# A change to a kernel

A Trainium2 kernel in Tile. Each change is traced through the code before it is run; then its result is given, and at the end why.

## The inputs

From the reference program:

~~~python
D_MODEL = 1024
BATCH = 1
SEQ = 1024
DEPTH = 1
CTX_LEN = 256
GRID_W = 64
EPS = 1e-6
SSD_EXPAND = 2
D_INNER = SSD_EXPAND * D_MODEL
HEAD_DIM = 64
N_HEADS = D_INNER // HEAD_DIM
N_GROUPS = 8
HEADS_PER_GROUP = N_HEADS // N_GROUPS
D_STATE = 128
D_CONV = 5
CHUNK = 128
DT_MIN = 1e-3
DT_MAX = 1e-1
GS = N_GROUPS * D_STATE
CONV_DIM = D_INNER + 2 * GS
FFT_WIDTH = D_MODEL
FFT_GROUPS = 8
FFT_GROUP_DIM = FFT_WIDTH // FFT_GROUPS
N_BRANCH = 2
DT_START = CONV_DIM
Z_START = DT_START + 2 * N_HEADS
FFT_START = Z_START + D_INNER
GATE_START = FFT_START + FFT_WIDTH
IN_WIDTH = GATE_START + N_BRANCH * D_MODEL
SSD_IN_WIDTH = Z_START
D_FF = 256 * ((8 * D_MODEL + 3 * 256 - 1) // (3 * 256))
kernel_name = 'hybrid_ssd_fourier_dit_block'
_first_inputs = setup_inputs
_narrow_inputs = setup_inputs
~~~

The reference program's inputs, by name, type and shape:

~~~text
x: float32 [1, 1024, 1024]
c: float32 [1, 1024]
ctx: float32 [1, 256, 1024]
c_ctx: float32 [1024]
w_ada: float32 [1, 1024, 6144]
b_ada: float32 [1, 6144]
norm1_g: float32 [1, 1024]
w_in: float32 [1, 1024, 9280]
conv_w: float32 [1, 5, 4096]
conv_b: float32 [1, 4096]
dt_bias: float32 [1, 2, 32]
a_log: float32 [1, 2, 32]
d_skip: float32 [1, 32]
ssd_norm_g: float32 [1, 2048]
w_ssd_out: float32 [1, 2048, 1024]
w_fft_out: float32 [1, 1024, 1024]
w_o: float32 [1, 1024, 1024]
norm2_g: float32 [1, 1024]
w_ffn_in: float32 [1, 1024, 5632]
w_ffn_out: float32 [1, 2816, 1024]
final_g: float32 [1024]
~~~

## The kernel

This version passes the check below. Parts that the changes do not touch are left out, as marked.

~~~python
import math
from contextlib import ExitStack
import numpy as np
import concourse.bass as bass
import concourse.tile as tile
from concourse import mybir
F32 = mybir.dt.float32
F32R = mybir.dt.float32r
AF = mybir.ActivationFunctionType
ALU = mybir.AluOpType
PSUM = bass.MemoryType.PSUM
P = 128
D = 1024
KT = D // P
L = 1024
LC = 256
NT = L // P
NTA = (L + LC) // P
NG = 8
HPG = 4
# ... lines 21 to 33 left out
def tables():
# ... lines 35 to 50 left out
    def stage_c(blk, sign):
# ... lines 52 to 56 left out
        for j, (r, c) in enumerate(outs):
# ... lines 58 to 68 left out
    tri_f = np.triu(np.ones((128, 128)))
    tri_b = np.tril(np.ones((128, 128)))
    e127 = np.zeros((128, 128))
    e127[127] = 1
    e0 = np.zeros((128, 128))
    e0[0] = 1
    c32 = lambda a: np.ascontiguousarray(a.astype(np.float32))
    return dict(
        t_four=c32(np.concatenate([stage_a, stage_b, cp0, cp1, cq0, cq1], axis=1)),
        t_misc=c32(np.concatenate([np.eye(128), tri_f, tri_b, e127, e0, np.ones((128, 128))], axis=1)),
    )
def layout(x, c, ctx, c_ctx, w_ada, b_ada, norm1_g, w_in, conv_w, conv_b, dt_bias, a_log,
# ... lines 81 to 86 left out
    out["xN"] = cc(x[0].reshape(NT, P, D))
# ... lines 88 to 92 left out
    out["rows"] = cc(np.concatenate([dt_bias[0].reshape(-1), a_log[0].reshape(-1), d_skip[0].reshape(-1)])[None, :])
# ... lines 94 to 103 left out
    out["wgate"] = kblk(wi[:, 7232:], P).reshape(16, P, 1024)
# ... lines 105 to 110 left out
    sel = [wf[:, k1], wf[:, neg[k1]], wf[:, k3], wf[:, neg[k3]]]
    sel = [s.reshape(4, P, 8, P).transpose(2, 1, 0, 3).reshape(8, P, 512) for s in sel]
    out["wfft"] = cc(np.stack([np.concatenate([sel[0], sel[2]], axis=2),
                               np.concatenate([sel[1], sel[3]], axis=2)], axis=1))
# ... lines 115 to 124 left out
def _build(nc, tc, h, o, hook, stop, es):
# ... lines 126 to 133 left out
    s_x = [scratch(f"s_x{g}", [P, 2, NTA, P]) for g in range(NG)]
    s_bt = [scratch(f"s_bt{g}", [P, NTA, P]) for g in range(NG)]
    s_bT = [scratch(f"s_bT{g}", [P, L]) for g in range(NG)]
    s_cT = [scratch(f"s_cT{g}", [P, L]) for g in range(NG)]
    s_a = scratch("s_a", [NG, NT, 2, HPG, P])
    s_gate = [scratch(f"s_gate{j}", [P, L]) for j in range(16)]
    s_y = [scratch(f"s_y{j}", [P, L]) for j in range(16)]
    s_u = [scratch(f"s_u{j}", [P, NT, 256]) for j in range(4)]
    s_xn = [scratch(f"s_xn{j}", [P, D]) for j in range(NT)]
    s_s = [scratch(f"s_s{j}", [P, L]) for j in range(NFF)]
    s_g = [scratch(f"s_g{j}", [1, D]) for j in range(2)]
    s_dt = scratch("s_dt", [64, 1280])
    s_q = scratch("s_q", [8, P, 512])
    s_ca = [scratch(f"s_ca{i}", [NFF // 2, P, 512]) for i in range(4)]
    s_cw = [scratch(f"s_cw{i}", [NFF // 2, P, 512]) for i in range(4)]
    const = es.enter_context(pool("const"))
    misc = const.tile([P, 6, P], F32, name="misc")
    nc.sync.dma_start(out=misc, in_=h["t_misc"].rearrange("p (a b) -> p a b", b=P))
    ident, tri_f, tri_b, e127, e0, ones = [misc[:, i, :] for i in range(6)]
    vecs = const.tile([P, NV], F32, name="vecs")
    nc.sync.dma_start(out=vecs, in_=h["vecs"])
    nhalf = const.tile([P, 16], F32, name="nhalf")
    nc.vector.memset(nhalf, -0.5)
    onec = const.tile([P, 1], F32, name="onec")
    nc.vector.memset(onec, 1.0 / D)
    ada = const.tile([P, 16, 2], F32, name="ada")
    sc1 = const.tile([P, 2, KT], F32, name="sc1")
    sv = const.tile([P, 2, KT], F32, name="sv")
    ada2 = const.tile([P, 16], F32, name="ada2")
    sc2 = const.tile([P, 8], F32, name="sc2")
# ... lines 164 to 170 stand in the diff
        return wsplit(raw, cols)
    def wsplit(raw, cols=1024, eng=None):
        hi = wp.tile([P, 1024], F32R, name="whi", bufs=NHL)
        lo = wp.tile([P, 1024], F32R, name="wlo", bufs=NHL)
        nc.scalar.copy(out=hi[:, :cols], in_=raw[:, :cols])
        (eng or nc.gpsimd).tensor_tensor(out=lo[:, :cols], in0=raw[:, :cols], in1=hi[:, :cols].bitcast(F32), op=ALU.subtract)
        return hi, lo
    def mm3(ps, a, b, start, stop):
        nc.tensor.matmul(ps, lhsT=a[0], rhs=b[0], start=start, stop=False)
        nc.tensor.matmul(ps, lhsT=a[0], rhs=b[1], start=False, stop=False)
        nc.tensor.matmul(ps, lhsT=a[1], rhs=b[0], start=False, stop=stop)
    def mm3m(dsts, a, start, stop):
        for i, j in ((0, 0), (0, 1), (1, 0)):
            for ps, b in dsts:
                nc.tensor.matmul(ps, lhsT=a[i], rhs=b[j], start=start and (i, j) == (0, 0),
                                 stop=stop and (i, j) == (1, 0))
    hstack, hstack_t, right = ExitStack(), ExitStack(), ExitStack()
    hpool = hstack.enter_context(pool("hpool", "left"))
    h_hi = [hpool.tile([P, L], F32R, name=f"hhi{k}") for k in range(KT)]
    h_lo = [hpool.tile([P, L], F32R, name=f"hlo{k}") for k in range(KT)]
    dpool = right.enter_context(pool("dpool", "right"))
# ... lines 192 to 199 stand in the diff
    hcpool = phA.enter_context(pool("hcpool", "right"))
    hc_hi = [hcpool.tile([P, LC], F32R, name=f"hchi{k}") for k in range(KT)]
    hc_lo = [hcpool.tile([P, LC], F32R, name=f"hclo{k}") for k in range(KT)]
    ppm = phA.enter_context(pool("ppm", "left", space=PSUM))
    def in_ps():
        return ppm.tile([P, 512], F32, name="mm", bufs=3)
    def in_k(pss, w, k, ctx):
        sl = slice(k * P, k * P + P)
        dst = [(pss[0], (h_hi[k][:, 0:512], h_lo[k][:, 0:512])), (pss[1], (h_hi[k][:, 512:], h_lo[k][:, 512:]))]
        if ctx:
            dst.append((pss[2][:, :LC], (hc_hi[k], hc_lo[k])))
        mm3m(dst, (w[0][:, sl], w[1][:, sl]), k == 0, k == KT - 1)
    with pool("p0", "right") as p0, pool("pp0", "left", space=PSUM) as pp0:
        svt = p0.tile([P, 2 * KT], F32, name="svt")
        nc.vector.tensor_scalar(out=svt, in0=vecs[:, 0:16], scalar1=0.5, scalar2=None, op0=ALU.mult)
        th = p0.tile([P, 16], F32, name="th")
        nc.scalar.activation(out=th, in_=svt, func=AF.Tanh)
        nc.vector.scalar_tensor_tensor(out=sv.rearrange("p a b -> p (a b)"), in0=th, scalar=1.0, in1=svt,
                                       op0=ALU.add, op1=ALU.mult)
        xt = [p0.tile([P, L], F32, name=f"xt{k}") for k in range(KT)]
        ct = p0.tile([P, KT, LC], F32, name="ct")
        wa = {}
        def ada_load(hf, k):
            w = wa[(hf, k)] = p0.tile([P, 2, 512], F32, name="wa", bufs=5)
            nc.sync.dma_start(out=w, in_=h["wada1"][hf, k].rearrange("p (a b) -> p a b", a=2))
        def ada_k(hf, k):
            if (hf, k) not in wa:
                ada_load(hf, k)
            w = wa.pop((hf, k))
# ... lines 229 to 237 left out
        def sumsq(src, n, name):
            acc = p0.tile([P, n], F32, name=name)
            for k in range(KT):
                sq = acc if k == 0 else p0.tile([P, L], F32, name="sq", bufs=2)[:, :n]
                nc.scalar.activation(out=sq, in_=src(k), func=AF.Square)
                if k:
                    nc.vector.tensor_tensor(out=acc, in0=acc, in1=sq, op=ALU.add)
            return acc
# ... lines 246 to 254 left out
        def rstd_bcast(rs, t0, nt):
            dg = p0.tile([P, L], F32, name="sq", bufs=2)[:, :512].rearrange("p (a b) -> p a b", b=P)
            for t in range(nt):
                nc.vector.tensor_scalar(out=dg[:, t, :], in0=ident, scalar1=rs[:, t0 + t:t0 + t + 1], scalar2=None, op0=ALU.mult)
# ... lines 259 to 261 left out
        def ada_end(hf):
            gr = p0.tile([2, 2, 512], F32, name="gr", bufs=1)
            tp = pp0.tile([P, 512], F32, name="gtr", tag="cps", bufs=1)
            for s in (1, 0):
                nc.scalar.copy(out=gr[:, s, :], in_=gv[hf][1 - s][:2, :])
            for s in (1, 0):
                for q in range(4):
                    nc.tensor.transpose(tp[:, (4 * s + q) * 2:(4 * s + q) * 2 + 2], gr[:, s, q * P:q * P + P], ident[:2, :2])
            for s in (1, 0):
                c0 = 8 * s + 4 * hf
                nc.vector.tensor_tensor(out=ada[:, c0:c0 + 4, :], in0=tp[:, 8 * s:8 * s + 8].rearrange("p (a b) -> p a b", b=2),
                                        in1=vecs[:, V_BA + c0:V_BA + c0 + 4, None].to_broadcast([P, 4, 2]), op=ALU.add)
            ks = slice(4 * hf, 4 * hf + 4)
            nc.vector.scalar_tensor_tensor(out=sc1[:, :, ks], in0=ada[:, 8 + 4 * hf:12 + 4 * hf, :].rearrange("p k b -> p b k"), scalar=1.0,
                                           in1=vecs[:, None, V_N1 + 4 * hf:V_N1 + 4 * hf + 4].to_broadcast([P, 2, 4]),
# ... lines 277 to 281 left out
        def modulated(k):
            sc, sh = sc1[:, 0, k:k + 1], ada[:, k, 0:1]
            if k < 4:
                nc.vector.tensor_scalar(out=xt[k], in0=xt[k], scalar1=sc, scalar2=sh, op0=ALU.mult, op1=ALU.add)
                nc.scalar.copy(out=h_hi[k], in_=xt[k])
# ... lines 287 to 294 left out
            nc.scalar.activation(out=cm, in_=cm, func=AF.Identity, scale=sc1[:, 1, k:k + 1], bias=ada[:, k, 1:2])
            nc.scalar.copy(out=hc_hi[k], in_=cm)
            nc.gpsimd.tensor_tensor(out=hc_lo[k], in0=cm, in1=hc_hi[k].bitcast(F32), op=ALU.subtract)
        gv = [[pp0.tile([P, 512], F32, name="gv", bufs=2) for _ in range(2)] for _ in range(2)]
        with tc.manual_schedule(engines={mybir.EngineType.PE, mybir.EngineType.SP}):
# ... lines 300 to 310 left out
            rs = rstd(sqacc, NT)
# ... lines 312 to 343 left out
    pa = phA.enter_context(pool("pa", "right"))
    ppa = phA.enter_context(pool("ppa", "left", space=PSUM))
    def ttile():
        return tpool.tile([P, 1024], F32R, name="tq", bufs=12)
    def small(p=P, cols=512):
        return pa.tile([p, cols], F32, name="sm", tag="sm", bufs=4)
    pads = [pa.tile([P, 1286], F32, name=f"pad{i}") for i in range(2)]
# ... lines 351 to 356 left out
    for nm in ("tr", "mm"):
        ppa.tile([P, 512], F32, name=nm, bufs=2 if nm == "tr" else 3)
    nmm = [0]
    def a_ps(n):
        nmm[0] += 1
        return [ppa.tile([P, 512], F32, name="mm", bufs=3) if nmm[0] % 2 else in_ps() for _ in range(n)]
    def a_transposes(b, part):
        dst = s_x[b // 2][:, b % 2] if b < 16 else s_bt[b - 16]
        q0, nq = ((0, 4), (4, 4), (8, 2))[part]
        tp = ppa.tile([P, 4, P], F32, name="tr", bufs=2)
        for q in range(nq):
            c0 = (q0 + q) * P if q0 < 8 else 1026 + q * P
            nc.tensor.transpose(tp[:, q, :], csl[b][:, c0:c0 + P], ident)
        st = small().rearrange("p (a b) -> p a b", b=P)
        nc.scalar.copy(out=st[:, :nq, :], in_=tp[:, :nq, :])
        nc.sync.dma_start(out=dst[:, q0:q0 + nq], in_=st[:, :nq, :])
    def a_conv(b, pd):
        kind = "x" if b < 16 else ("b" if b < 24 else "c")
        n = 1024 if kind == "c" else 1282
        v = csl[b] = pa.tile([P, 1282], F32, name="cv", bufs=2)
        nc.scalar.activation(out=v[:, :n], in_=pd[:, 0:n], func=AF.Identity, scale=cwh[:, 5 * b:5 * b + 1],
# ... lines 378 to 392 left out
    def single_end(b, pss):
        pd = pads[b % 2]
        nc.scalar.copy(out=pd[:, 2:514], in_=pss[0])
        nc.scalar.copy(out=pd[:, 514:1026], in_=pss[1])
        nc.scalar.copy(out=pd[:, 1028:1284], in_=pss[2][:, :LC])
# ... lines 398 to 401 left out
    hB11, hB12, hB21, hB22 = quad(0, 0), quad(0, 1), quad(1, 0), quad(1, 1)
    hT1, hT2, hT3 = [None] * 4, [None] * 4, [None] * 4
    hT4 = hB12
    def h_combos():
        for i in range(4):
            for q in range(2):
                nc.sync.dma_start(out=s_q[2 * i + q], in_=hB12[i][q].bitcast(F32))
        for i in range(4):
            f = []
            for src in (hB11, hB12, hB21, hB22):
                t = small()
# ... lines 413 to 415 left out
            def put(src, dst, e):
                nc.scalar.copy(out=dst[0], in_=src)
# ... lines 418 to 420 left out
            tt(out=b11, in0=b12, in1=b11, op=ALU.subtract)
            tt(out=b12, in0=b22, in1=b12, op=ALU.subtract)
            tt(out=b22, in0=b22, in1=b11, op=ALU.subtract)
            tt(out=b21, in0=b21, in1=b22, op=ALU.subtract)
            hT1[i], hT2[i], hT3[i] = [put(src, tuple(t[:, 512 * q:512 * q + 512] for q in range(2)), e) for src, t, e in
                                      ((b11, ttile(), 0), (b22, ttile(), 1), (b12, ttile(), 0))]
            put(b21, hT4[i], 1)
    def prod(a, b, ps, c=None, cps=None, c0=0, first=True, last=True):
        for i in range(4):
            sl = slice(i * P, i * P + P)
            lhs = (a[0][:, sl], a[1][:, sl])
            for x, y in ((0, 0), (0, 1), (1, 0)):
                if b is not None:
                    nc.tensor.matmul(ps, lhsT=lhs[x], rhs=b[i][y], start=i == 0 and (x, y) == (0, 0), stop=i == 3 and (x, y) == (1, 0))
                if cps is not None:
                    nc.tensor.matmul(cps, lhsT=lhs[x], rhs=(hc_hi, hc_lo)[y][c0 + i], start=first and i == 0 and (x, y) == (0, 0),
                                     stop=last and i == 3 and (x, y) == (1, 0))
    def pair(src, tr, ctx, emit, late=False):
        raw = []
        for q in range(2):
            r = wp.tile([P, 1024], F32, name="wraw", bufs=NRAW)
            nc.sync.dma_start(out=r, in_=src[q])
            raw.append(r)
        tt = nc.vector.tensor_tensor
        tr = list(tr)
# ... lines 446 to 452 stand in the diff
        cps = None
        if ctx:
            cps, = a_ps(1)
        cx = (lambda j: cps[:, 256 * j:256 * j + 256]) if ctx else (lambda j: None)
        prod(halves(w0, 0), hB11, p1, cps=cx(0), c0=0, last=False)
        prod(halves(w0, 512), hB21, p2, cps=cx(0), c0=4, first=False)
        trs()
        w1 = wsplit(raw[1]) if ctx else None
        if not ctx:
            hi = wp.tile([P, 1024], F32R, name="whi", bufs=NHL)
            lo = wp.tile([P, 1024], F32R, name="wlo", bufs=NHL)
            nc.scalar.copy(out=hi[:, 512:], in_=raw[1][:, 512:])
            tt(out=lo[:, 512:], in0=raw[1][:, 512:], in1=hi[:, 512:].bitcast(F32), op=ALU.subtract)
            w1 = (hi, lo)
        a11, a12, a21, a22 = raw[0][:, :512], raw[0][:, 512:], raw[1][:, :512], raw[1][:, 512:]
        tt(out=a22, in0=a21, in1=a22, op=ALU.add)
        tt(out=a21, in0=a11, in1=a21, op=ALU.subtract)
        tt(out=a11, in0=a22, in1=a11, op=ALU.subtract)
        tt(out=a12, in0=a12, in1=a11, op=ALU.subtract)
        def fourth():
            ps, = a_ps(1)
            if ctx:
                prod(halves(w1, 0), None, None, cps=cx(1), c0=0, last=False)
            prod(halves(w1, 512), hT4, ps, cps=cx(1), c0=4, first=False)
            trs()
            return ps
        def one(w, c, b):
            ps, = a_ps(1)
            prod(halves(w, c), b, ps)
            trs()
            return ps
# ... lines 484 to 497 left out
        emit(p1, p2, p3, p4, p5, p6, p7, cps)
    def combine(c11, c12, c21, c22, p1, p2, p3, p4, p5, p6, p7):
        tt = nc.vector.tensor_tensor
        u = pa.tile([P, 512], F32, name="cu", bufs=1)
        nc.scalar.copy(out=u, in_=p1)
        tt(out=c11, in0=u, in1=p2, op=ALU.add)
        tt(out=c12, in0=u, in1=p6, op=ALU.add)
        tt(out=c21, in0=c12, in1=p7, op=ALU.add)
        tt(out=c12, in0=c12, in1=p3, op=ALU.add)
        tt(out=c22, in0=c21, in1=p5, op=ALU.add)
        tt(out=c12, in0=c12, in1=p5, op=ALU.add)
        tt(out=c21, in0=c21, in1=p4, op=ALU.add)
    def block_pair(b):
        ctx = b < 24
        def emit(p1, p2, p3, p4, p5, p6, p7, cps):
            if ctx:
                for q in range(2):
                    nc.scalar.copy(out=pads[q][:, 1028:1284], in_=cps[:, 256 * q:256 * q + 256])
            combine(pads[0][:, 2:514], pads[0][:, 514:1026], pads[1][:, 2:514], pads[1][:, 514:1026], p1, p2, p3, p4, p5, p6, p7)
            for q in range(2):
                a_conv(b + q, pads[q])
        tr = [(bb, part) for bb in (b - 2, b - 1) for part in range(3)] if b <= 24 else []
        pair([h["wxbc"][b], h["wxbc"][b + 1]], tr, ctx, emit, b == 2)
    def dt_product():
        w = wload(h["wdt"], 512)
        pss = a_ps(3)
        for k in range(KT):
            sl = slice(64 * k, 64 * k + 64)
            mm3m([(pss[0][:64], (h_hi[k][:, 0:512], h_lo[k][:, 0:512])),
                  (pss[1][:64], (h_hi[k][:, 512:], h_lo[k][:, 512:])),
                  (pss[2][:64, :LC], (hc_hi[k], hc_lo[k]))], (w[0][:, sl], w[1][:, sl]), k == 0, k == KT - 1)
        dT = pa.tile([P, 1282], F32, name="cv", bufs=2)[:64]
        nc.scalar.copy(out=dT[:, 0:512], in_=pss[0][:64])
# ... lines 531 to 613 stand in the diff
        for k in range(KT):
            sl = slice(k * P, k * P + P)
            mm3m([(pss[0], (h_hi[k][:, 0:512], h_lo[k][:, 0:512])), (pss[1], (h_hi[k][:, 512:], h_lo[k][:, 512:]))],
                 (hi[:, sl], lo[:, sl]), k == 0, k == KT - 1)
        for hf in range(2):
            g_ = pa.tile([P, 512], F32, name="cu", bufs=1)
            nc.scalar.activation(out=g_, in_=pss[hf], func=AF.Tanh, scale=0.5)
            nc.sync.dma_start(out=s_gate[j][:, 512 * hf:512 * hf + 512], in_=g_)
    dt_product()
    gate_single(15)
    pss1 = single_mm(1)
    h_combos()
    single_end(0, pss0)
    single_end(1, pss1)
    steps = [("x", b) for b in range(2, 24, 2)]
# ... lines 629 to 650 stand in the diff
        wstack.close()
        return
    phB = ExitStack()
    gtp = hstack.enter_context(pool("gtp", "left"))
    ppg_ = hstack.enter_context(pool("ppg", "left", space=PSUM))
    pb = phB.enter_context(pool("pb", "right"))
    ppb = phB.enter_context(pool("ppb", "right", space=PSUM))
    GSCHED = (0, 0, 0, 0, 0, 0, 0)
    NPRE = 96 + 4 * sum(GSCHED)
    RT = 1
    ZSB, FOFF = 12, 4
    def fill_ps():
        return ppg_.tile([P, 512], F32, name="fill", bufs=3)
    zs_of = {}
    def tm_units(wi):
        w = [wload(h["wzf"][wi, kh]) for kh in range(2)]
        for t in range(NT):
            ps = fill_ps()[:, :256]
            for k in range(KT):
                hi, lo = w[k // 4]
                wsl = slice((k % 4) * 256, (k % 4) * 256 + 256)
                tsl = slice(t * P, t * P + P)
                mm3(ps, (h_hi[k][:, tsl], h_lo[k][:, tsl]), (hi[:, wsl], lo[:, wsl]), k == 0, k == KT - 1)
            if wi < NG:
                z = pb.tile([P, 256], F32, name="zs", bufs=ZSB)
                nc.scalar.activation(out=z, in_=ps, func=AF.Tanh, scale=0.5)
                nc.vector.scalar_tensor_tensor(out=z, in0=z, scalar=1.0, in1=ps, op0=ALU.add, op1=ALU.mult)
                zs_of[(wi, t)] = z
            else:
                u = pb.tile([P, 256], F32, name="ust", bufs=2)
                nc.scalar.copy(out=u, in_=ps)
                nc.sync.dma_start(out=s_u[wi - NG][:, t, :], in_=u)
            yield
    def gate_units(j):
        hi, lo = wload(h["wgate"][j])
        pss = [fill_ps() for _ in range(2)]
        for k in range(KT):
# ... lines 688 to 690 left out
            if k == KT - 1:
                for hf in range(2):
                    gt = gtp.tile([P, 512], F32, name="gt", bufs=2)
                    nc.scalar.activation(out=gt, in_=pss[hf], func=AF.Tanh, scale=0.5)
# ... lines 695 to 697 left out
    bc4 = lambda ap: ap.rearrange("p (a j) -> p a j", a=2)[:, :, :, None].to_broadcast([P, 2, 2, HD])
    v4 = lambda ap: ap.rearrange("p (a j e) -> p a j e", a=2, e=HD)
    vj = lambda ap: ap.rearrange("p (j e) -> p j e", e=HD)
    bcj = lambda ap: ap[:, :, None].to_broadcast([P, HPG, HD])
    orf = [8, 9, 0, 1, 2, 3, 4, 5, 6]
    orb = [9, 8, 7, 6, 5, 4, 3, 2, 1]
    class Group:
        def __init__(self, g):
# ... lines 706 to 710 left out
            self.yz = [None] * NT
# ... lines 712 to 732 left out
        def state_a(self, i):
            g, cf, cb = self.g, orf[i], orb[i]
            xf = pb.tile([P, 256], F32, name="xwf", bufs=2)
            xb = pb.tile([P, 256], F32, name="xwb", bufs=2)
            nc.vector.tensor_tensor(out=v4(xf), in0=self.X(cf), in1=bc4(wst_all[:, cf, self.hs]), op=ALU.mult)
            nc.gpsimd.tensor_tensor(out=v4(xb), in0=self.X(cb), in1=bc4(wst_all[:, cb, 32 + 4 * g:36 + 4 * g]), op=ALU.mult)
            self.st[i] = (xf, xb)
        def state_b(self, i):
            g, cf, cb = self.g, orf[i], orb[i]
            xf, xb = self.st.pop(i)
            st = ppb.tile([P, 512], F32, name="st", bufs=1)
            nc.tensor.matmul(st[:, 0:256], lhsT=self.Bt(cf), rhs=xf, start=True, stop=True)
            nc.tensor.matmul(st[:, 256:512], lhsT=self.Bt(cb), rhs=xb, start=True, stop=True)
            for d, S in ((0, self.Sf), (1, self.Sb)):
                sn = pb.tile([P, 256], F32, name=f"S{d}", bufs=9)
                sv_ = st[:, 256 * d:256 * d + 256]
                if i == 0:
                    nc.scalar.copy(out=sn, in_=sv_)
                else:
                    for j in range(HPG):
                        hd_ = slice(j * HD, j * HD + HD)
                        nc.vector.scalar_tensor_tensor(out=sn[:, hd_], in0=S[-1][:, hd_], scalar=decp[:, i, d, 4 * g + j:4 * g + j + 1],
                                                       in1=sv_[:, hd_], op0=ALU.mult, op1=ALU.add)
                S.append(sn)
        def y_load(self, c):
# ... lines 758 to 760 left out
            nc.sync.dma_start(out=abc.rearrange("p a b c -> p (a b c)"),
                              in_=s_a[self.g, c].rearrange("d j l -> (d j l)")[None, :].broadcast_to([P, 1024]))
            self.abc = abc
        def y_a(self, c):
# ... lines 765 to 771 left out
            for d in range(2):
                for j in range(HPG):
                    hd = 32 * d + 4 * g + j
                    nc.scalar.activation(out=abc[:, d, j, :], in_=abc[:, d, j, :], func=AF.Identity, scale=-1.0, bias=a_all[:, c, hd:hd + 1])
            E = abc[:, 0]
            nc.vector.copy_predicated(out=E, mask=tri_b.bitcast(mybir.dt.int32)[:, None, :].to_broadcast([P, HPG, P]), data=abc[:, 1])
            nc.scalar.activation(out=E, in_=E, func=AF.Exp)
            G = pb.tile([P, HPG, P], F32, name="G", bufs=2)
            nc.vector.tensor_tensor(out=G, in0=E, in1=cb[:, None, :].to_broadcast([P, HPG, P]), op=ALU.mult)
# ... lines 781 to 783 left out
            nc.vector.scalar_tensor_tensor(out=cd, in0=cb, scalar=1.0, in1=ident, op0=ALU.mult, op1=ALU.mult, accum_out=dg[:, 4:5])
            nc.vector.scalar_tensor_tensor(out=dg[:, 0:4], in0=dt_all[:, c, 32 + 4 * g:36 + 4 * g], scalar=dg[:, 4:5],
                                           in1=rows[:, 128 + 4 * g:132 + 4 * g], op0=ALU.mult, op1=ALU.add)
            y2 = pb.tile([P, 2, HPG, HD], F32, name="y2", bufs=2)
            eab = ea_all[:, c, :].rearrange("p (d h) -> p d h", d=2)[:, :, self.hs]
            nc.vector.tensor_tensor(out=y2, in0=yo.rearrange("p (d j e) -> p d j e", d=2, e=HD),
                                    in1=eab[:, :, :, None].to_broadcast([P, 2, HPG, HD]), op=ALU.mult)
# ... lines 791 to 803 left out
        def y_b2(self, c):
            yd, xd = self.yq.pop(c)
# ... lines 806 to 809 left out
            nc.vector.tensor_tensor(out=yc, in0=yc, in1=zs_of.pop((self.g, c)), op=ALU.mult)
            nc.scalar.activation(out=xd, in_=yc, func=AF.Square, accum_out=self.ssq[:, c % 2:c % 2 + 1])
            self.yz[c] = yc
            if c % 2 == 1:
# ... lines 814 to 816 left out
                nc.gpsimd.tensor_tensor(out=rs, in0=ssq, in1=nhalf[:, :2], op=ALU.pow)
                for cc in (c - 1, c):
                    nc.scalar.activation(out=self.yz[cc], in_=self.yz[cc], func=AF.Copy, scale=rs[:, cc % 2:cc % 2 + 1])
        def y_c(self, c):
            if c % 2 == 0:
                self.yst = pb.tile([P, 2, 2, P], F32, name="yst", bufs=1)
            tp = ppb.tile([P, 512], F32, name="ytr", bufs=1)
            for hh in range(2):
                nc.tensor.transpose(tp[:, hh * P:hh * P + P], self.yz[c][:, hh * P:hh * P + P], ident)
            for hh in range(2):
                gi = V_SG + 2 * self.g + hh
                nc.scalar.activation(out=self.yst[:, hh, c % 2, :], in_=tp[:, hh * P:hh * P + P], func=AF.Copy,
                                     scale=vecs[:, gi:gi + 1])
            self.yz[c] = None
            if c % 2 == 1:
                for hh in range(2):
                    nc.sync.dma_start(out=s_y[2 * self.g + hh][:, (c - 1) * P:(c + 1) * P],
                                      in_=self.yst[:, hh].rearrange("p a b -> p (a b)"))
    def fill_stream():
        yield from tm_units(0)
        jg = 2 * NGP
        for g in range(NG - 1):
            for _ in range(GSCHED[g]):
                yield from gate_units(jg)
                jg += 1
# ... lines 842 to 848 stand in the diff
    nfill = [0]
    def run_fill(n):
        while nfill[0] < n:
            nfill[0] += 1
            try:
                next(fill)
            except StopIteration:
                return
    groups = {0: Group(0)}
    groups[0].load_states()
    groups[0].state_a(0)
    for i in range(9):
        if i + 1 < 9:
            groups[0].state_a(i + 1)
        groups[0].state_b(i)
        run_fill(i)
    run_fill(8)
    LAG = 4
    nticks = NG * NT
    groups[0].y_load(0)
    for n in range(nticks + LAG + 1):
        g, c = divmod(n, NT)
        if n < nticks:
            if c == 0 and g + 1 < NG:
                groups[g + 1] = Group(g + 1)
                groups[g + 1].load_states()
                groups[g + 1].state_a(0)
        if n >= 1 and n - 1 < nticks:
            groups[(n - 1) // NT].y_b((n - 1) % NT)
            groups[(n - 1) // NT].y_b2((n - 1) % NT)
        if n < nticks:
            groups[g].y_a(c)
            if n + 1 < nticks:
                groups[(n + 1) // NT].y_load((n + 1) % NT)
            if g + 1 < NG:
# ... lines 884 to 887 left out
        if n >= LAG and n - LAG < nticks:
            groups[(n - LAG) // NT].y_c((n - LAG) % NT)
        if n < nticks - NT:
            run_fill(8 + FOFF + ((NPRE - 8 - FOFF) * (n + 1)) // (nticks - NT))
# ... lines 892 to 901 left out
    pq = right.enter_context(pool("pq", "right"))
    ph = [pq.tile([P, 16, 33], F32R, name=f"ph{i}") for i in range(8)]
    pl = [pq.tile([P, 16, 33], F32R, name=f"pl{i}") for i in range(8)]
    xh64 = pq.tile([8, 16, 33], F32R, name="xh64")
    xl64 = pq.tile([8, 16, 33], F32R, name="xl64")
# ... lines 907 to 914 left out
    with pool("pc", "right") as pc, pool("ppc", "right", space=PSUM) as ppc:
# ... lines 916 to 920 left out
        def stage_c_evac(b0, b1, hi, lo, np_):
# ... lines 922 to 926 left out
            for a, b, src in hv:
                nc.scalar.copy(out=a, in_=src)
# ... lines 929 to 937 left out
        U, at, bt = {}, {}, {}
        def stage_a(i):
            pr, gg = divmod(i, 2)
            if gg == 0:
                U[pr] = pc.tile([P, NT, 256], F32, name="U", bufs=2)
                nc.sync.dma_start(out=U[pr], in_=s_u[pr])
            at[i] = pc.tile([P, 8, 16, 8], F32, name="at", bufs=3)
            for hf in range(2):
                ps = ppc.tile([P, 512], F32, name="sab", bufs=4)
                for t in range(4):
                    nc.tensor.matmul(ps[:, t * P:t * P + P], lhsT=U[pr][:, 4 * hf + t, gg * P:gg * P + P], rhs=t_a, start=True, stop=True)
                psv = ps.rearrange("p (r i c) -> p i r c", i=8, c=8)
                if hf == 0:
                    nc.scalar.copy(out=at[i][:, :, 0:8, :], in_=psv)
                else:
                    nc.vector.tensor_copy(out=at[i][:, :, 8:16, :], in_=psv)
        def stage_b(i):
# ... lines 955 to 957 left out
            for hf in range(2):
                ps = ppc.tile([P, 512], F32, name="sab", bufs=4)
                for t in range(4):
                    nc.tensor.matmul(ps[:, t * P:t * P + P], lhsT=at[i][:, 4 * hf + t].rearrange("p r c -> p (r c)"), rhs=t_b,
                                     start=True, stop=True)
                psv = ps.rearrange("p (i d k) -> p i d k", d=2, k=64)
                if hf == 0:
                    nc.scalar.copy(out=bt[pr][:, 0:4, :, gg, :], in_=psv)
                else:
                    nc.vector.tensor_copy(out=bt[pr][:, 4:8, :, gg, :], in_=psv)
# ... lines 968 to 991 left out
    def y_split(pl_, i, rbufs, bufs):
# ... lines 993 to 999 left out
        nc.scalar.copy(out=hi, in_=raw)
        nc.vector.tensor_tensor(out=lo, in0=raw, in1=hi.bitcast(F32), op=ALU.subtract)
        return hi, lo
    with pool("pc2", "left") as pc, pool("ppc2", "left", space=PSUM) as ppc:
# ... lines 1004 to 1011 left out
        for jd in range(8):
# ... lines 1013 to 1016 left out
            ra, rb = wf_.pop(jd)
# ... lines 1018 to 1035 left out
            for hf in range(2):
                nc.scalar.copy(out=sqs[:, 8 * hf:8 * hf + 8, :], in_=sq[hf][:, :264].rearrange("p (r c) -> p r c", c=33))
# ... lines 1038 to 1057 left out
    with pool("pd", "left") as pd_, pool("ppd", "left", space=PSUM) as ppd:
        ada_acc = [None]
        def ada_step(i):
# ... lines 1061 to 1063 left out
            acc = ada_acc[0]
            w = pdx.tile([P, 2, 512], F32, name="dx", tag="dx", bufs=5)
            nc.sync.dma_start(out=w, in_=h["wada2"][piece, 2 * kk:2 * kk + 2, :, 512 * q:512 * q + 512].rearrange("k p c -> p k c"))
            for r in range(2):
                k = 2 * kk + r
                if k == 0:
                    nc.vector.tensor_scalar(out=acc, in0=w[:, 0, :], scalar1=sv[:, 0, 0:1], scalar2=None, op0=ALU.mult)
                else:
                    nc.vector.scalar_tensor_tensor(out=acc, in0=w[:, r, :], scalar=sv[:, 0, k:k + 1], in1=acc, op0=ALU.mult, op1=ALU.add)
            if kk == 3:
                cps = ppd.tile([P, 512], F32, name="aps", bufs=1)
                if piece in (0, 3):
                    nc.tensor.matmul(cps[:1, :], lhsT=ones[:, 0:1], rhs=acc, start=True, stop=True)
                    row = w[:1, 0, :]
                    nc.scalar.copy(out=row, in_=cps[:1, :])
                    nc.sync.dma_start(out=s_g[piece // 3][:, 512 * q:512 * q + 512], in_=row)
                else:
                    c0 = 8 * piece - 8 + 4 * q
                    for j in range(4):
                        nc.tensor.matmul(cps[:, j:j + 1], lhsT=acc[:, j * P:j * P + P], rhs=ones[:, 0:1], start=True, stop=True)
                    nc.vector.tensor_tensor(out=ada2[:, c0:c0 + 4], in0=cps[:, 0:4],
                                            in1=vecs[:, V_BA + 24 + c0:V_BA + 28 + c0], op=ALU.add)
        for kh in range(2):
# ... lines 1087 to 1089 left out
            for jd in range(8):
# ... lines 1091 to 1101 left out
                for hf in range(2):
# ... lines 1103 to 1105 left out
                    if kh == 1:
                        a, b = mtile(F32R), mtile(F32R)
                        nc.scalar.copy(out=a, in_=m1[jd][hf])
# ... lines 1109 to 1117 left out
    def bcast_row(pl_, name, j, scale, rtag="growr"):
# ... lines 1119 to 1126 left out
        if scale != 1.0:
            nc.vector.tensor_scalar(out=t, in0=t, scalar1=scale, scalar2=None, op0=ALU.mult)
        return t
    opB11, opB21 = [None] * 4, [None] * 4
    def msplit(src, e=0):
        a, b = mtile(F32R), mtile(F32R)
        nc.scalar.copy(out=a, in_=src)
# ... lines 1134 to 1136 left out
    with pool("pe", "left") as pe, pool("ppe", "left", space=PSUM) as ppe:
        g1bc = bcast_row(pe, "g1bc", 0, 0.5, "xx1")
        ssq = pe.tile([P, NT, 2], F32, name="essq")
        xx = {}
        for dh in range(2):
# ... lines 1142 to 1149 left out
            for k in range(KT):
# ... lines 1151 to 1158 left out
                nc.scalar.copy(out=hi, in_=raw)
                nc.gpsimd.tensor_tensor(out=lo, in0=raw, in1=hi.bitcast(F32), op=ALU.subtract)
                wo.append((hi, lo))
            for t in range(NT):
                hf, tt = t // 4, t % 4
                ts_ = slice(tt * P, tt * P + P)
                ps = ppe.tile([P, 512], F32, name="em", bufs=3)
                for k in range(KT):
                    mm3(ps, (mg[k][hf][0][:, ts_], mg[k][hf][1][:, ts_]), wo[k], k == 0, k == KT - 1)
# ... lines 1168 to 1170 left out
                nc.vector.tensor_tensor(out=x_, in0=ps, in1=g1bc[:, ds_], op=ALU.mult)
                (nc.gpsimd if dh == 1 and t < NT - 1 else nc.vector).tensor_tensor(out=x_, in0=x_, in1=xr, op=ALU.add)
# ... lines 1173 to 1181 left out
                for q in range(2):
                    nc.vector.tensor_scalar(out=xx[(t, q)], in0=xx[(t, q)], scalar1=ms[:, 1:2], scalar2=None, op0=ALU.mult)
                    tp = ppe.tile([P, 4, P], F32, name="etr", bufs=2)
                    for i in range(4):
                        nc.tensor.transpose(tp[:, i, :], xx[(t, q)][:, i * P:i * P + P], ident)
                    for i in range(4):
                        k = 4 * q + i
                        if i % 2:
                            nc.scalar.activation(out=h2[hf][:, k, ts_], in_=tp[:, i, :], func=AF.Identity,
                                                 scale=sc2[:, k:k + 1], bias=sh2[:, k:k + 1])
# ... lines 1192 to 1206 left out
    def opsplit(src, e):
        a = fa.tile([P, 512], F32R, name="oph", bufs=5)
        b = fa.tile([P, 512], F32R, name="opl", bufs=5)
        nc.scalar.copy(out=a, in_=src)
        (nc.gpsimd if e else nc.vector).tensor_tensor(out=b, in0=src, in1=a.bitcast(F32), op=ALU.subtract)
        return a, b
    def product(ps, a, b):
        for i in range(4):
            sl = slice(i * P, i * P + P)
            mm3(ps, (a[0][:, sl], a[1][:, sl]), b[i], i == 0, i == 3)
# ... lines 1217 to 1234 left out
    def tsplit(src, e=0):
        a = mp2.tile([P, 512], F32R, name="m2", tag="m2", bufs=24)
        b = mp2.tile([P, 512], F32R, name="m2", tag="m2", bufs=24)
        nc.scalar.copy(out=a, in_=src)
# ... lines 1239 to 1269 left out
    with pool("fb", "right") as fb, pool("fg", "right") as fg:
        def sums(k, dst, b11, b21, b12, b22, first):
            t = [fg.tile([P, 512], F32, name="fo", bufs=5) for _ in range(4)]
            for q, (x, y, op) in enumerate(first(t)):
# ... lines 1274 to 1290 left out
        for j in range(NFF):
# ... lines 1292 to 1294 left out
            s1, w2, s3, w4 = wc.pop(j) if j in wc else w_combos(j)
            if j not in f12:
                f_first(j)
            p1, p2 = f12.pop(j)
# ... lines 1299 to 1302 left out
            fw.pop((j, 0))
            fw.pop((j, 1))
# ... lines 1305 to 1310 left out
            nc.scalar.copy(out=u, in_=p1)
            nc.vector.tensor_tensor(out=c11, in0=u, in1=p2, op=ALU.add)
            nc.scalar.copy(out=c12, in_=p3)
# ... lines 1314 to 1332 left out
    with pool("pg", "left") as pg:
# ... lines 1334 to 1342 left out
        def product_steps(operands, nl=0, split_b=None):
            nset[0] += 1
            acc = [ppf.tile([P, 512], F32, name="fp", bufs=5) if nset[0] % 2 or i == 0 else
                   ppx.tile([P, 512], F32, name="fq", bufs=3) for i in range(4)]
            def mms(t, k, a, b):
                sl = slice(t * P, t * P + P)
                mm3(acc[t], (a[0][:, sl], a[1][:, sl]), b, k == 0, k == KH - 1)
# ... lines 1350 to 1359 left out
            return acc
        def bsplit(src):
            a = pg.tile([P, 512], F32R, name="gbh", bufs=3)
            b = pg.tile([P, 512], F32R, name="gbl", bufs=3)
            nc.scalar.copy(out=a, in_=src)
            nc.vector.tensor_tensor(out=b, in0=src, in1=a.bitcast(F32), op=ALU.subtract)
            return a, b
        def acc4(nm):
            return [pg.tile([P, 512], F32, name=f"{nm}{t}") for t in range(4)]
# ... lines 1369 to 1384 left out
        for t in range(4):
            nc.scalar.copy(out=x1[t], in_=p1[t])
# ... lines 1387 to 1403 left out
        gss = pg.tile([P, NT, 4], F32, name="gss")
# ... lines 1405 to 1415 left out
        for t in range(4):
            nc.scalar.copy(out=x5[t], in_=p5[t])
# ... lines 1418 to 1441 left out
        with tc.manual_schedule(engines={mybir.EngineType.PE}):
            p4 = product_steps(ops4, 3)
            for t in range(4):
# ... lines 1445 to 1448 left out
                nc.scalar.activation(out=x5[t], in_=x5[t], func=AF.Copy, scale=rs)
# ... lines 1450 to 1452 left out
def kernel(**inputs):
# ... lines 1454 to 1458 left out
    o = nc.dram_tensor("out_y", (NT, P, D), F32, kind="ExternalOutput").ap()
# ... lines 1460 to 1464 left out
~~~

## The check

Each version is built for the chip and then run in the instruction-level simulator with its race detector on. The run must end, and the outputs must be finite and agree with the reference within bounds. A version can fail by a data race, a semaphore race, a deadlock, NaN or inf, wrong values, a read of memory that it has not written, or a refusal by the build. The simulator fills memory that was never written with NaN and refuses most reads of bytes that still belong to an earlier tile. Tile gives a tile its slot at its first write; tiles of one tag take their slots in the order in which the code first writes them, while other ready work may be reordered; a deadlock over slots is found when the kernel is built.

## Change 1, to the kernel above

~~~diff
--- before.py
+++ after.py
@@ -164,7 +164,7 @@
     wstack = ExitStack()
     wp = wstack.enter_context(pool("wp", "right"))
     NRAW, NHL = 2, 3
-    NGP, DTP = 5, 14
+    NGP = 5
     def wload(src, cols=1024):
         raw = wp.tile([P, 1024], F32, name="wraw", bufs=NRAW)
         nc.sync.dma_start(out=raw[:, :cols], in_=src)
@@ -192,8 +192,9 @@
     dt_all = dpool.tile([P, NTA, 64], F32, name="dt_all")
     a_all = dpool.tile([P, NTA, 64], F32, name="a_all")
     wst_all = dpool.tile([P, NTA, 64], F32, name="wst_all")
-    ea_all = dpool.tile([P, NT, 64], F32, name="ea_all")
-    decp = dpool.tile([P, 9, 2, 32], F32, name="decp")
+    ead = dpool.tile([P, NT * 64 + 9 * 64], F32, name="ead")
+    ea_all = ead[:, :NT * 64].rearrange("p (a b) -> p a b", b=64)
+    decp = ead[:, NT * 64:].rearrange("p (a b c) -> p a b c", b=2, c=32)
     rows = dpool.tile([P, 160], F32, name="rows")
     nc.sync.dma_start(out=rows, in_=h["rows"].broadcast_to([P, 160]))
     phA = ExitStack()
@@ -446,7 +447,8 @@
         def trs(n=1):
             for _ in range(n):
                 if tr:
-                    a_transposes(*tr.pop(0))
+                    f = tr.pop(0)
+                    f() if callable(f) else a_transposes(*f)
         w0 = wsplit(raw[0])
         p1, = a_ps(1)
         p2, = a_ps(1)
@@ -531,83 +533,104 @@
         nc.scalar.copy(out=dT[:, 512:1024], in_=pss[1][:64])
         nc.scalar.copy(out=dT[:, 1024:1280], in_=pss[2][:64, :LC])
         nc.sync.dma_start(out=s_dt, in_=dT[:, :1280])
-    def phase_dt():
-        dT = pa.tile([P, 1282], F32, name="cv", bufs=2)[:64]
-        nc.sync.dma_start(out=dT[:, :1280], in_=s_dt)
-        ue = pa.tile([P, 1282], F32, name="cv", bufs=2)
-        u = ue[:, :640].rearrange("p (a b) -> p a b", b=64)
-        for q0 in (0, 5):
+    def dt_steps():
+        u = dt_all
+        uf = u.rearrange("p a b -> p (a b)")
+        e = ead[:, :640]
+        r = pq = a_all.rearrange("p a b -> p (a b)")
+        acc = wst_all.rearrange("p a b -> p (a b)")
+        ex = acc.rearrange("p (a b) -> p a b", b=64)
+        da = e.rearrange("p (a b) -> p a b", b=64)
+        ae = rows[:, 64:128]
+        cf = [1.0 / ((2 * k + 1) * 4.0 ** k) for k in range(9)]
+        stt = nc.vector.scalar_tensor_tensor
+        keep = {}
+        def load():
+            dT = keep["dT"] = pa.tile([P, 1282], F32, name="cv", bufs=2)[:64]
+            nc.sync.dma_start(out=dT[:, :1280], in_=s_dt)
+            nc.scalar.activation(out=ae, in_=ae, func=AF.Exp)
+        def turn(q0):
+            dT = keep["dT"]
             tp = ppa.tile([P, 512], F32, name="tr", bufs=2)
             for q in range(5):
                 nc.tensor.transpose(tp[:, q * 64:q * 64 + 64], dT[:, (q0 + q) * P:(q0 + q + 1) * P], ident[:64, :64])
             nc.vector.tensor_tensor(out=u[:, q0:q0 + 5, :], in0=tp[:, :320].rearrange("p (a b) -> p a b", b=64),
                                     in1=rows[:, None, 0:64].to_broadcast([P, 5, 64]), op=ALU.add)
-        uf = u.rearrange("p a b -> p (a b)")
-        e = ue[:, 640:1280]
-        r = pq = a_all.rearrange("p a b -> p (a b)")
-        acc = wst_all.rearrange("p a b -> p (a b)")
-        nc.vector.scalar_tensor_tensor(out=e, in0=uf, scalar=-1.0, in1=uf, op0=ALU.mult, op1=ALU.min)
-        nc.scalar.activation(out=e, in_=e, func=AF.Exp)
-        nc.vector.tensor_scalar(out=r, in0=e, scalar1=2.0, scalar2=None, op0=ALU.add)
-        nc.vector.reciprocal(out=r, in_=r)
-        nc.vector.scalar_tensor_tensor(out=e, in0=e, scalar=2.0, in1=r, op0=ALU.mult, op1=ALU.mult)
-        nc.vector.tensor_tensor(out=pq, in0=e, in1=e, op=ALU.mult)
-        cf = [1.0 / ((2 * k + 1) * 4.0 ** k) for k in range(9)]
-        nc.vector.tensor_scalar(out=acc, in0=pq, scalar1=cf[8], scalar2=None, op0=ALU.mult)
-        for k in range(7, 0, -1):
-            nc.vector.scalar_tensor_tensor(out=acc, in0=acc, scalar=cf[k], in1=pq, op0=ALU.add, op1=ALU.mult)
-        nc.vector.scalar_tensor_tensor(out=acc, in0=acc, scalar=1.0, in1=e, op0=ALU.add, op1=ALU.mult)
-        dtf = dt_all.rearrange("p a b -> p (a b)")
-        nc.vector.scalar_tensor_tensor(out=dtf, in0=uf, scalar=0.0, in1=acc, op0=ALU.max, op1=ALU.add)
-        ae = rows[:, 64:128]
-        nc.scalar.activation(out=ae, in_=ae, func=AF.Exp)
-        da = e.rearrange("p (a b) -> p a b", b=64)
-        nc.vector.scalar_tensor_tensor(out=da, in0=dt_all, scalar=-1.0, in1=ae[:, None, :].to_broadcast([P, NTA, 64]),
-                                       op0=ALU.mult, op1=ALU.mult)
-        for d, tri in ((0, tri_f), (1, tri_b)):
+        def soft_a():
+            stt(out=e, in0=uf, scalar=-1.0, in1=uf, op0=ALU.mult, op1=ALU.min)
+            nc.scalar.activation(out=e, in_=e, func=AF.Exp)
+            nc.vector.tensor_scalar(out=r, in0=e, scalar1=2.0, scalar2=None, op0=ALU.add)
+            nc.vector.reciprocal(out=r, in_=r)
+        def soft_b():
+            stt(out=e, in0=e, scalar=2.0, in1=r, op0=ALU.mult, op1=ALU.mult)
+            nc.vector.tensor_tensor(out=pq, in0=e, in1=e, op=ALU.mult)
+            nc.vector.tensor_scalar(out=acc, in0=pq, scalar1=cf[8], scalar2=None, op0=ALU.mult)
+        def poly(k0):
+            for k in (k0, k0 - 1):
+                if k > 0:
+                    stt(out=acc, in0=acc, scalar=cf[k], in1=pq, op0=ALU.add, op1=ALU.mult)
+        def soft_c():
+            stt(out=acc, in0=acc, scalar=1.0, in1=e, op0=ALU.add, op1=ALU.mult)
+            stt(out=uf, in0=uf, scalar=0.0, in1=acc, op0=ALU.max, op1=ALU.add)
+            stt(out=da, in0=dt_all, scalar=-1.0, in1=ae[:, None, :].to_broadcast([P, NTA, 64]), op0=ALU.mult, op1=ALU.mult)
+        def cumulate():
+            for d, tri in ((0, tri_f), (1, tri_b)):
+                ps = ppa.tile([P, 512], F32, name="tr", bufs=2)
+                nc.tensor.matmul(ps[:, :320], lhsT=tri, rhs=da[:, :, 32 * d:32 * d + 32], start=True, stop=True)
+                nc.scalar.copy(out=a_all[:, :, 32 * d:32 * d + 32], in_=ps[:, :320].rearrange("p (a b) -> p a b", b=32))
+        def ends(d):
             ps = ppa.tile([P, 512], F32, name="tr", bufs=2)
-            nc.tensor.matmul(ps[:, :320], lhsT=tri, rhs=da[:, :, 32 * d:32 * d + 32], start=True, stop=True)
-            nc.scalar.copy(out=a_all[:, :, 32 * d:32 * d + 32], in_=ps[:, :320].rearrange("p (a b) -> p a b", b=32))
-        ex = acc.rearrange("p (a b) -> p a b", b=64)
-        for d, sel in ((0, e127), (1, e0)):
-            ps = ppa.tile([P, 512], F32, name="tr", bufs=2)
-            nc.tensor.matmul(ps[:, :320], lhsT=sel, rhs=a_all[:, :, 32 * d:32 * d + 32], start=True, stop=True)
+            nc.tensor.matmul(ps[:, :320], lhsT=(e127, e0)[d], rhs=a_all[:, :, 32 * d:32 * d + 32], start=True, stop=True)
             psv = ps[:, :320].rearrange("p (a b) -> p a b", b=32)
             nc.vector.tensor_tensor(out=ex[:, :, 32 * d:32 * d + 32], in0=psv, in1=a_all[:, :, 32 * d:32 * d + 32], op=ALU.subtract)
-            order = [8, 9, 0, 1, 2, 3, 4, 5, 6] if d == 0 else [9, 8, 7, 6, 5, 4, 3, 2, 1]
-            for i, c_ in enumerate(order):
-                nc.scalar.activation(out=decp[:, i, d, :], in_=psv[:, c_, :], func=AF.Exp)
-        nc.scalar.activation(out=ex, in_=ex, func=AF.Exp)
-        nc.vector.tensor_tensor(out=wst_all, in0=dt_all, in1=ex, op=ALU.mult)
-        nc.scalar.activation(out=ea_all, in_=a_all[:, :NT, :], func=AF.Exp)
-        ar = pa.tile([P, 1282], F32, name="cv", bufs=2)[:64, :1024].rearrange("p (a b) -> p a b", b=P)
-        for q0 in (0, 4):
+            if d == 0:
+                nc.scalar.activation(out=decp[:, 0:2, 0, :], in_=psv[:, 8:10, :], func=AF.Exp)
+                nc.scalar.activation(out=decp[:, 2:9, 0, :], in_=psv[:, 0:7, :], func=AF.Exp)
+            else:
+                nc.scalar.activation(out=decp[:, :, 1, :], in_=psv[:, 9:0:-1, :], func=AF.Exp)
+        def weights():
+            nc.scalar.activation(out=ex, in_=ex, func=AF.Exp)
+            nc.vector.tensor_tensor(out=wst_all, in0=dt_all, in1=ex, op=ALU.mult)
+            nc.scalar.activation(out=ea_all, in_=a_all[:, :NT, :], func=AF.Exp)
+        def rows_out(q0):
+            if q0 == 0:
+                keep["ar"] = pa.tile([P, 1282], F32, name="cv", bufs=2)[:64, :1024].rearrange("p (a b) -> p a b", b=P)
+            ar = keep["ar"]
             tp = ppa.tile([P, 4, P], F32, name="tr", bufs=2)
             for q in range(4):
                 nc.tensor.transpose(tp[:64, q, :], a_all[:, q0 + q, :], ident)
             nc.scalar.activation(out=ar[:, q0:q0 + 4, :], in_=tp[:64], func=AF.Copy, scale=-1.0)
-        for d in range(2):
-            for g in range(NG):
-                nc.sync.dma_start(out=s_a[g, :, d].rearrange("c j l -> j c l"),
-                                  in_=ar[32 * d + 4 * g:32 * d + 4 * g + 4])
-        lg, cl = u[:, :NT, :], dt_all[:, :NT, :]
-        el = e[:, :NT * 64].rearrange("p (a b) -> p a b", b=64)
-        dc = pa.tile([P, 1282], F32, name="cv", bufs=2)[:, :NT * 64].rearrange("p (a b) -> p a b", b=64)
-        nc.vector.tensor_scalar(out=dc, in0=cl, scalar1=1.2e-38, scalar2=None, op0=ALU.max)
-        nc.scalar.activation(out=lg, in_=dc, func=AF.Ln)
-        nc.scalar.activation(out=el, in_=lg, func=AF.Exp, scale=-1.0)
-        nc.vector.tensor_tensor(out=el, in0=el, in1=dc, op=ALU.mult)
-        nc.vector.scalar_tensor_tensor(out=lg, in0=el, scalar=-1.0, in1=lg, op0=ALU.add, op1=ALU.add)
-        nc.vector.tensor_tensor(out=a_all[:, :NT, :], in0=lg, in1=a_all[:, :NT, :], op=ALU.subtract)
-        nc.vector.tensor_tensor(out=tri_b, in0=tri_b, in1=ident, op=ALU.subtract)
-    def gate_pair(j):
+            if q0 == 4:
+                for d in range(2):
+                    for g in range(NG):
+                        nc.sync.dma_start(out=s_a[g, :, d].rearrange("c j l -> j c l"),
+                                          in_=ar[32 * d + 4 * g:32 * d + 4 * g + 4])
+        def log_a():
+            le = pa.tile([P, 1282], F32, name="cv", bufs=2)
+            keep["lg"], keep["el"] = [le[:, 512 * q:512 * q + 512].rearrange("p (a b) -> p a b", b=64) for q in range(2)]
+            dc = keep["dc"] = pa.tile([P, 1282], F32, name="cv", bufs=2)[:, :NT * 64].rearrange("p (a b) -> p a b", b=64)
+            nc.vector.tensor_scalar(out=dc, in0=dt_all[:, :NT, :], scalar1=1.2e-38, scalar2=None, op0=ALU.max)
+            nc.scalar.activation(out=keep["lg"], in_=dc, func=AF.Ln)
+            nc.scalar.activation(out=keep["el"], in_=keep["lg"], func=AF.Exp, scale=-1.0)
+        def log_b():
+            lg, el = keep["lg"], keep["el"]
+            nc.vector.tensor_tensor(out=el, in0=el, in1=keep["dc"], op=ALU.mult)
+            stt(out=lg, in0=el, scalar=-1.0, in1=lg, op0=ALU.add, op1=ALU.add)
+            nc.vector.tensor_tensor(out=a_all[:, :NT, :], in0=lg, in1=a_all[:, :NT, :], op=ALU.subtract)
+            nc.vector.tensor_tensor(out=tri_b, in0=tri_b, in1=ident, op=ALU.subtract)
+        part = lambda f, *a: (lambda: f(*a))
+        both = lambda f, x, y: (lambda: (f(x), f(y)))
+        return [[load, both(turn, 0, 5), soft_a, soft_b, part(poly, 7), part(poly, 5)],
+                [lambda: (poly(3), poly(1)), soft_c, cumulate, part(ends,0),part(ends,1), lambda: (weights(), rows_out(0), rows_out(4))],
+                [log_a, log_b]]
+    def gate_pair(j, tr=()):
         def emit(p1, p2, p3, p4, p5, p6, p7, cps):
             combine(pads[0][:, 2:514], pads[0][:, 514:1026], pads[1][:, 2:514], pads[1][:, 514:1026], p1, p2, p3, p4, p5, p6, p7)
             for q in range(2):
                 g_ = pads[q][:, 2:1026]
                 nc.scalar.activation(out=g_, in_=g_, func=AF.Tanh, scale=0.5)
                 nc.sync.dma_start(out=s_gate[j + q], in_=g_)
-        pair([h["wgate"][j], h["wgate"][j + 1]], [], False, emit)
+        pair([h["wgate"][j], h["wgate"][j + 1]], tr, False, emit)
     def gate_single(j):
         hi, lo = wload(h["wgate"][j])
         pss = a_ps(2)
@@ -629,22 +652,24 @@
     for i in range(4):
         steps += [("g", 2 * i), ("x", 24 + 2 * i)]
     steps += [("g", 8)]
+    def restore(i):
+        for q in range(2):
+            t = small()
+            nc.sync.dma_start(out=t, in_=s_q[2 * i + q])
+            nc.vector.tensor_copy(out=hB12[i][q], in_=t)
+    rest = [lambda i=i: restore(i) for i in range(4)]
+    nothing = lambda: None
+    later = dt_steps() + [[], [nothing, nothing] + rest]
     for i, (kd, b) in enumerate(steps):
         if kd == "x":
             block_pair(b)
         else:
-            gate_pair(b)
-        if i == DTP:
-            phase_dt()
-    for i in range(4):
-        for q in range(2):
-            t = small()
-            nc.sync.dma_start(out=t, in_=s_q[2 * i + q])
-            nc.vector.tensor_copy(out=hB12[i][q], in_=t)
+            gate_pair(b, later.pop(0))
+    gate_single(14)
     hstack_t.close()
     phA.close()
     if hook is not None:
-        for nm, t in (("dt_all", dt_all), ("a_all", a_all), ("wst_all", wst_all), ("ea_all", ea_all), ("decp", decp)):
+        for nm, t in (("dt_all", dt_all), ("a_all", a_all), ("wst_all", wst_all), ("ead", ead)):
             hook(nm, t)
     if stop == "A":
         right.close(); hstack.close()
@@ -842,7 +867,7 @@
             if g in (1, 3, 5, 6):
                 yield from tm_units(NG + (1, 3, 5, 6).index(g))
             yield from tm_units(g + 1)
-        while jg < 15:
+        while jg < 14:
             yield from gate_units(jg)
             jg += 1
     fill = fill_stream()
~~~

### Trace

1. The diff, hunk by hunk.
 - Hunk 1: `DTP` is dropped; `NGP` stays 5.
 - Hunk 2: `ea_all` and `decp` become views of one tile `ead` of 512 + 576 = 1088 words per partition.
 - Hunk 3: `trs` accepts a callable as well as a tuple for `a_transposes`.
 - Hunk 4: `phase_dt` is cut into closures returned by `dt_steps()` as three lists. It touches `cv` (2 slots), PSUM tag `tr` (2 slots), `dt_all`, `a_all`, `wst_all`, `ead`, `rows`, `s_dt`, `s_a`, `tri_b`. `gate_pair` takes `tr`.
 - Hunk 5: each gate pair pops one list from `later`; the restore of `hB12` moves into the last pair; `gate_single(14)` is added; the hook names `ead`.
 - Hunk 6: the gate fill stops at 14 instead of 15.

2. Count of lists and slots in hunk 5. `steps` is x2, x4, ..., x22 (11 entries), then g0, x24, g2, x26, g4, x28, g6, x30, g8. There are five gate pairs. `later` holds three lists from `dt_steps()`, then `[]`, then `[nothing, nothing] + rest`, five in all, so `pop(0)` never runs dry. The printed `trs()` calls are one after p1/p2, one in `fourth`, and one in each `one`. Seven products with four of them through `one` give six calls. The lists have 6, 6, 2, 0 and 6 items, so nothing is left over if the calls stand so. The calls of `fourth` and `one` are in left-out lines.

3. Space in hunk 2. Before: NT*64 = 512 and 9*2*32 = 576 words; after: 1088 words in one tile. There is no growth. The temporary `e = ead[:, :640]` replaces `ue[:, 640:1280]`. It overlaps all of `ea_all` and the first 128 words of `decp`. Does a result get written over a live temporary? `da` is last read by the matmuls in `cumulate`; `decp` is written in `ends` and `ea_all` in `weights`, both later in the code and on the same tile. Tile orders a write after earlier reads of one tile, so the values survive.

4. Values of the chain. `u` is now `dt_all` itself. `soft_c` does `stt(out=uf, in0=uf, scalar=0.0, in1=acc, ...)`, same element in and out, and then reads `dt_all` for `da`. `r`/`pq` are `a_all`, last read in `poly(1)` before `cumulate` writes `a_all`. `poly(7)`, `poly(5)`, `poly(3)`, `poly(1)` cover k = 7..1, with k = 0 skipped by `if k > 0`. `9:0:-1` gives 9, 8, ..., 1, nine rows, matching the old order list for d = 1; for d = 0, 8:10 and 0:7 give 8, 9, 0..6. Correct, provided a negative step is accepted in a slice; the Trainium skill does not rule on that notation, though it names a unit step of -1 as a valid VectorE stride.

5. The `cv` tag with its two slots. Who holds them when `load` asks for one? The writer is `v = csl[b] = pa.tile([P, 1282], F32, name="cv", bufs=2)` in `a_conv`. In `block_pair(b)` both `a_conv(b)` and `a_conv(b + 1)` run in `emit`, at the end. Their readers are `nc.tensor.transpose(tp[:, q, :], csl[b][:, c0:c0 + P], ident)`, called from the next block pair's list: `tr = [(bb, part) for bb in (b - 2, b - 1) for part in range(3)] if b <= 24`.
 - First trips: pair 2 transposes 0 and 1 while its products run, and its `emit` then takes the slots for 2 and 3. Consistent.
 - Middle trip: pair 12 transposes 10 and 11, then takes slots for 12 and 13.
 - Pair 22: transposes 20 and 21, then its `emit` writes `csl[22]` and `csl[23]` into both slots. Their readers are the six transposes listed by pair 24.
 - Between them stands g0, whose `later.pop(0)` is `[load, both(turn, 0, 5), soft_a, soft_b, ...]`.

6. The request in g0. `load` runs `keep["dT"] = pa.tile([P, 1282], F32, name="cv", bufs=2)[:64]` and writes it first with `nc.sync.dma_start(out=dT[:, :1280], in_=s_dt)`. That is a third `cv` tile while 22 and 23 occupy both slots. A tile is released only after all its accessors, so the DMA needs one of the two released, `csl[22]` at the earliest, after `a_transposes(22, 0..2)`, which the code emits in pair 24. In the old code `phase_dt` ran after `i == DTP` = 14, which is x26, when 22 and 23 had already been transposed; that is why no clash existed there.

7. Can the scheduler escape by moving pair 24's transposes ahead of the DMA? Other ready work may be reordered, and `csl[22]` is ready by itself. But `a_transposes` writes `tp = ppa.tile([P, 4, P], F32, name="tr", bufs=2)`, and `turn` writes `tp = ppa.tile([P, 512], F32, name="tr", bufs=2)`, the same tag in the same pool. Tiles of one tag are first written in code order, so the `tr` tiles of `turn(0)` and `turn(5)` must be written before the one of `a_transposes(22, 0)`. The first write of `turn(0)` is `nc.tensor.transpose(..., dT[:, ...], ident[:64, :64])`, which needs the DMA into `dT`. The ring is:
 - DMA into `dT` waits for the slot of `csl[22]` (or 23);
 - that slot waits for `a_transposes(22, ...)` (or 23);
 - those wait for their turn in tag `tr`, behind `turn(0)`;
 - `turn(0)` waits for the DMA into `dT`.
 The same holds with 23 in place of 22, since its parts come later still in tag `tr`. The ring closes on every schedule.

8. Could `csl[22]` have no reader after g0? `b = 22` and `b + 1 = 23` are kind "b" (below 24), and `dst = ... else s_bt[b - 16]` sends them to `s_bt[6]` and `s_bt[7]`; the only printed calls for those are pair 24's, since `b <= 24` holds there. The left-out lines of `a_conv` may read `v` as well, but additional readers only delay the release. Nothing printed in g0 transposes them. The finding of step 7 stands.

9. The other `cv` requests. In g2, `rows_out(0)` takes one `cv` after x24, whose tiles 24 and 25 are kind "c" and appear in no transpose list. In g4, `log_a` takes two, `le` and `dc`, after x26, likewise. `keep["dT"]` has its last reader in `turn(5)` and `ar` in `rows_out(4)`. These would close.

10. Restore in g8. `hB12` is also `hT4`, read in `fourth`. Two `nothing` items shift the restores to the third `trs` and later; if `fourth` is second or earlier the old values are read first. The order is in left-out lines. `gate_single(14)` reads all of `h_hi`/`h_lo` after the four restores.

11. Gate 14 in hunk 6. `jg` starts at 10 and now ends at 13; 14 and 15 both go through `gate_single`. Pairs cover 0..9. All 16 `s_gate` tensors are written once.

12. Weighing. The cycle of step 7 is certain and is met while slots are allocated at build, before any value is computed. The negative slice and the place of `fourth` are only open points. The forecast is a deadlock over slots: `load` in the first gate pair asks for a `cv` slot while both belong to `csl[22]` and `csl[23]`, whose transposes stand behind `turn` in tag `tr`.

Verdict before the run: it deadlocks (chance of passing: 4 in 100).

### Result

The version deadlocked.

~~~text
DeadlockException: Deadlock detected!
Tile cv_3576 (needed by I-3577, InstDMACopy from kernel.py::550) is waiting for a slot of tag 'cv' (without tag= or offset=, a tile's tag is its name) of pool 'pa' (bufs=2); all of that tag's slots are held by cv_3526, cv_3534.
Tile mm_4071 (needed by I-4073, InstMatmult from kernel.py::435) is waiting for a slot of tag 'mm' (without tag= or offset=, a tile's tag is its name) of pool 'ppa' (bufs=3); all of that tag's slots are held by mm_3891, mm_3947, mm_3988.
Tile mm_4072 (needed by I-4085, InstMatmult from kernel.py::435) is waiting for a slot of tag 'mm' (without tag= or offset=, a tile's tag is its name) of pool 'ppm' (bufs=3); all of that tag's slots are held by mm_3927, mm_3966, mm_4005.
Tile whi_4148 (needed by I-4150, InstTensorCopy from kernel.py::175) is waiting for a slot of tag 'whi' (without tag= or offset=, a tile's tag is its name) of pool 'wp' (bufs=3); all of that tag's slots are held by whi_4067, whi_4097, whi_4118.
Tile wraw_4205 (needed by I-4206, InstDMACopy from kernel.py::443) is waiting for a slot of tag 'wraw' (without tag= or offset=, a tile's tag is its name) of pool 'wp' (bufs=2); all of that tag's slots are held by wraw_4065, wraw_4203.
If the tiles on a line above must be live at the same time, raise bufs= for their tag or give some of them another tag.
  line 1485, in kernel: with tile.TileContext(nc, schedule_with_timeline_sim=True) as tc:
~~~

## Trying a fix

Steps 6 and 7 found this: cv_3576, written by I-3577, is dT of load, and holders cv_3526 and cv_3534 are csl[22] and csl[23]. The repair must start the dt lists after pair 24's transposes; putting the spare empty list first does so and keeps five lists.

~~~diff
--- before.py
+++ after.py
@@ -660,5 +660,5 @@
     rest = [lambda i=i: restore(i) for i in range(4)]
     nothing = lambda: None
-    later = dt_steps() + [[], [nothing, nothing] + rest]
+    later = [[]] + dt_steps() + [[nothing, nothing] + rest]
     for i, (kd, b) in enumerate(steps):
         if kd == "x":
~~~

Pair 24's six transposes now precede load and turn in the code, so both cv slots can free. The dt lists fall in g2, g4 and g6, each after a pair of kind c without later transposes, and the restore stays in g8. No space is added. The remaining risks are left-out readers of cv, the place of fourth before the restores, and values that the deadlock hid; these weigh little. Chance of passing: 85 in 100.

The patched version passed the check.

The run confirms that the deadlock is gone and that the outputs agree; the patched version was not run on a chip. The patch cures the fault for the check and adds no ordering beyond the move. It gives up the overlap of the dt work with g0, whose list is now empty, and uses g6 in place of the idle place there. Putting pair 24 ahead of g0 in `steps` is another place to mend; no run printed here tests it. The text before the run says that the repair "must" start the dt lists after pair 24's transposes, which is too strict: a third `cv` slot, or a tag of its own for `dT`, would also open this ring if the space allows it, as the message suggests with its advice on `bufs=` and tags.

## Why change 1 failed

The case turns on the rule stated with the check: tiles of one tag are first written in code order, so a reader of a held `cv` slot cannot pass `turn` in tag `tr`. Before the change `phase_dt` stood after x26, behind the transposes of 22 and 23. The message prints no `tr` line; that link rests on the code.

On a chip. The build stops while the instructions are being ordered, so no program exists and nothing reaches a chip.

The trace in hindsight. The forecast was right, and step 7 decided it on the request found in step 6. The message confirms the `cv` half; the `tr` half stands on the code, since no `tr` tile is printed as waiting.

Steps 2 and 10 rested on left-out lines for the calls of `fourth` and `one`. Step 4 left `9:0:-1` open. That slice, the restores and `gate_single(14)` all stand in the patched version, which passed, and that settles those doubts for this check.

To carry over. When work that takes a slot is moved earlier in a kernel, list which tiles of that tag are live at the new place and where their last readers stand. Then check whether those readers wait, through another shared tag or through data, for the moved work itself.
